# A change to a kernel

A Trainium2 kernel in raw Bass. Each change is traced through the code before it is run; then its result is given, and at the end why.

## The inputs

From the reference program:

~~~python
D_MODEL = 1024
BATCH = 1
SEQ = 512
DEPTH = 1
GRID_W = 64
CTX_LEN = 256
HEAD_DIM = 64
ATT_W = D_MODEL // 2
NA_HEADS = ATT_W // HEAD_DIM
NA_ROWS_MAX = 8
NA_COLS = 16
NA_QCOLS = 16
SG_W = D_MODEL // 4
SG_GROUPS = 4
SG_CHUNK = 128
CV_W = D_MODEL // 4
CV_GROUPS = 4
CV_KERNEL = 31
MIX_W = ATT_W + SG_W + CV_W
N_IN = 3 * ATT_W + 2 * SG_W + 2 * CV_W
D_FF = 256 * ((8 * D_MODEL // 3 + 255) // 256)
FFN_KERNEL = 3
EPS = 1e-6
NEG_INF = -1e30
ATT_HEADS = 8
ATT_WIDTH = ATT_HEADS * HEAD_DIM
CONV_GROUPS = 8
CONV_WIDTH = D_MODEL - ATT_WIDTH
CONV_K = 3
FFN_CONV_K = 3
D_FF_2 = 2816
Q_BLOCK = 128
RMS_EPS = 1e-6
IN_COLS = 3 * ATT_WIDTH + 3 * CONV_WIDTH + 2 * D_MODEL
IN_SPLITS = (ATT_WIDTH, 2 * ATT_WIDTH, 3 * ATT_WIDTH,
             3 * ATT_WIDTH + CONV_WIDTH, 3 * ATT_WIDTH + 2 * CONV_WIDTH,
             3 * ATT_WIDTH + 3 * CONV_WIDTH, 3 * ATT_WIDTH + 3 * CONV_WIDTH + D_MODEL)
_drawn_inputs = setup_inputs
def setup_inputs(seed=0):
    out = dict(first_inputs(seed))
    for name, value in second_inputs(seed + 1).items():
        if name != "x":
            out[name + "_2"] = value
    return out
def setup_inputs(seed=0):
    import zlib
    import numpy as np
    out = dict(_drawn_inputs(seed))
    spreads = {}
    factors = {'norm1_g': 2.992,
     'na_rpb': 4.91,
     'sg_norm_g': 6.116,
     'sg_norm_b': 8.0,
     'sg_b': 3.152,
     'cv_b': 8.0,
     'cv_norm_g': 18.297,
     'cv_norm_b': 40.027,
     'ffn_conv_b': 21.477,
     'norm2_g': 6.006}
    for name, (base, spread) in spreads.items():
        noise = np.random.default_rng([zlib.crc32(name.encode()), seed]).standard_normal(out[name].shape)
        drawn = base * np.exp(spread * noise) if base else spread * noise
        out[name] = __import__('jax').numpy.asarray(drawn.astype(out[name].dtype))
    for name, factor in factors.items():
        out[name] = (out[name] * factor).astype(out[name].dtype)
    return out
~~~

## The kernel

This version passes the check below. Parts that the changes do not touch are left out, as marked.

~~~python
from contextlib import ExitStack
import numpy as np
import concourse.bass as bass
from concourse import mybir
from concourse.alu_op_type import AluOpType as ALU
F32 = mybir.dt.float32
F32R = mybir.dt.float32r
ACT = mybir.ActivationFunctionType
AX = mybir.AxisListType
P = 128
D = 1024
KC = D // P
T = 512
TT = T // P
CTX = 256
CT = CTX // P
HD = 64
HEADS = 8
ATT = HEADS * HD
AC = ATT // P
# ... lines 21 to 25 left out
PAD = TAPS // 2
DFF = 2816
FC = DFF // P
GRID_W = 64
ROWS = T // GRID_W
WIN = 16
# ... lines 32 to 34 left out
SPAN_START = [min(max(WIN * b - WIN // 2, 0), GRID_W - SPAN) for b in range(CBLK)]
SPAN_OFFS = sorted({SPAN_START[b] - WIN * b for b in range(CBLK)}, reverse=True)
SCALE = HD ** -0.5
# ... lines 38 to 58 left out
_at = 0
for _name, _n in CONST_SIZES:
    CONSTS[_name] = (_at, _n)
# ... lines 62 to 67 stand in the diff
OUT_SPLIT = 6
EARLY = 7
# ... lines 70 to 75 stand in the diff
    def __init__(self, io):
        self.io, self.load, self.tile_load, self.where, self.first, self.n_rows = io, [], [], [], {}, EARLY_ROWS
    def row(self):
        self.load.append(("row", self.io["ada_rows"][self.n_rows, :, :], SLOT, self.n_rows))
# ... lines 80 to 85 left out
    def block(self, group, name, o):
        w = self.io[name]
        at = 0
        for n in split_sizes(w.shape[2]):
            self.tile(group, w[o, :, at:at + n, :], n * P, at, n)
            at += n
# ... lines 92 to 94 left out
def load_order(io):
# ... lines 96 to 111 left out
    l.tile("last", io["w_out_last"][:, :], OUT_SPLIT * P, 0, OUT_SPLIT)
# ... lines 113 to 118 left out
    for o in range(KC):
        l.block("down", "w_ffn_down", o)
    for o in range(2 * AC):
# ... lines 122 to 131 stand in the diff
    for o in range(KC):
        l.block("out2", "w_out2", o)
    for f in range(FC):
        l.block("up2", "w_up2", f)
        l.block("up2", "w_up2", FC + f)
# ... lines 137 to 139 left out
ROUND_WEIGHTS = [1.2] * 4 + [1.05] * 8 + [0.8] * 6
def mixer_order(first):
    fill, turn = [], [0]
# ... lines 143 to 147 left out
    def block(group, kind="product", chunks=KC):
        b = bank()
        return [(1.0, (kind, group, first[group], j, b, j == chunks - 1)) for j in range(chunks)]
    def keys(c):
        own = block(f"k{c}")
# ... lines 153 to 156 left out
    k2 = keys(2)
    fill += k2[:4] + [(0.8, ("sg_turn", 0, other(k2[0][1][4])))] + k2[4:]
    q2 = block("q2")
# ... lines 160 to 172 left out
    total, done, order, at = sum(w for w, _ in fill), 0.0, [step for _, step in first_of_all], 0
    weights = sum(ROUND_WEIGHTS)
# ... lines 175 to 191 left out
    for i in range(pairs + 2):
        if i < pairs:
            fill_until(f"q{i // CBLK}")
            order.append(("scores", i))
        fill_to(i, 0.55)
        if 1 <= i <= pairs:
            order.append(("turn", i - 1))
        fill_to(i, 1.0)
# ... lines 200 to 205 stand in the diff
            return stack.enter_context(nc.sbuf_tensor(name, shape, dt))
        def semaphore(name):
            return whole.enter_context(nc.semaphore(name))
        x = sb(whole, "x_res", [P, KC, T])
        h_hi = sb(whole, "h_hi", [P, KC, T], F32R)
        h_lo = sb(whole, "h_lo", [P, KC, T], F32R)
        cols = sb(whole, "cols_sb", [P, N_COLUMNS])
        consts = sb(whole, "consts_sb", [P, N_CONSTS])
# ... lines 214 to 217 left out
        normed = sb(whole, "normed", [P, 2, T])
        exact = sb(whole, "exact", [P, 2, T])
        small = sb(whole, "small", [P, TT])
        std = sb(whole, "std", [P, 2 * TT])
        rstd = sb(whole, "rstd", [P, 2 * TT])
        raw = sb(whole, "raw_w", [P, RAW, SLOT])
# ... lines 224 to 232 stand in the diff
            with ExitStack() as mixer:
                mods = sb(mixer, "mods", [P, KC, 4])
                gains = sb(mixer, "gains", [P, KC, 2])
                k_loc = sb(mixer, "k_loc", [P, AC, T])
                q_loc = sb(mixer, "q_loc", [P, AC, T])
# ... lines 238 to 259 left out
            with ExitStack() as ffn:
                a_hi = sb(ffn, "a_hi", [P, FC, T], F32R)
                a_lo = sb(ffn, "a_lo", [P, FC, T], F32R)
        with ExitStack() as branch:
            att_hi = sb(branch, "att_hi", [P, AC, T], F32R)
# ... lines 265 to 280 stand in the diff
                y_buf = sb(merge, "y_buf", [P, KC, T])
                pairs = sb(merge, "square_pairs", [P, 4, T])
        with ExitStack() as ffn2:
# ... lines 284 to 286 left out
        def col(name, i=0):
            at = COLUMNS[name][0] + i
            return cols[:, at:at + 1]
# ... lines 290 to 292 left out
        def const(name):
            at, n = CONSTS[name]
            return consts[:, at:at + n]
        identity = const("identity")
# ... lines 297 to 301 left out
        sums, means, square_sums, stds, sg_factors = (stats[:, n * TT:(n + 1) * TT] for n in range(5))
        probs, probs_t = (squares, normed), (exact, probs_more)
        early = [v_mid[:, 0:2, :], q_loc[:, 0:2, :], q_loc[:, 2:4, :], sg_out[:, :, :], sg_v[:, :, :], v_ctx[:, :, :], probs_more[:, :, :]]
# ... lines 305 to 311 stand in the diff
            return a.rearrange("p (g r c) -> p r g c", r=ROWS, c=GROUP)
        def rows_of(a):
            return a.rearrange("p (r g c) -> p r g c", r=ROWS, c=GROUP)
        low, high = slice(0, P // 2), slice(P // 2, P)
        loads = load_order(io)
# ... lines 317 to 323 stand in the diff
        s_early = [semaphore(f"in_early{i}") for i in range(EARLY)]
        s_x = [semaphore(f"in_x{i}") for i in range(KC // 2)]
        s_raw = [semaphore(f"in_raw{i}") for i in range(RAW)]
        s_hi = semaphore("tile_hi")
        s_lo = semaphore("tile_ready")
        s_used = semaphore("tile_used")
        s_cleared, s_modulation, s_ada_sums, s_selected = (semaphore(n) for n in ("cleared", "ada_tile", "ada_sums", "ada_selected"))
        s_row = semaphore("ada_row")
        s_ones, s_pads, s_silu_c, s_silu_row = (semaphore(n) for n in ("ones", "pads", "silu_c", "silu_row"))
        s_own = semaphore("vector_own")
        s_own_act = semaphore("scalar_own")
# ... lines 335 to 342 left out
        norm_sems = [[semaphore(f"norm{i}_{n}") for n in NORM_COUNTS] for i in range(2)]
# ... lines 344 to 362 left out
        h_ctx.plain, h_ctx.exact, h_ctx.hi, h_ctx.lo = (Count(semaphore(f"context_{n}"), 0) for n in ("plain", "exact", "hi", "lo"))
        s_factor, s_factor_ctx, s_xn, s_mods, s_gains, s_mod = (
            semaphore(n) for n in ("factor", "factor_ctx", "x_normed", "mods", "gains", "mod"))
        s_cv_gate, s_cv_in, s_tap_v = (semaphore(n) for n in ("cv_gate", "cv_in", "tap_v"))
        s_gelu_v, s_gelu_u, s_sg_turned, s_sg_copied, s_sg_centred, s_sg_root, s_sg_ready, s_sg_mixed, s_sg_done = (
            semaphore(n) for n in ("gelu_v", "gelu_u", "sg_turned", "sg_copied", "sg_centred", "sg_root", "sg_ready",
                                   "sg_mixed", "sg_done"))
        s_k_sum, s_k, s_v_sum, s_v, s_q = (semaphore(n) for n in ("k_sum", "k", "v_sum", "v", "q"))
        s_scores, s_max, s_exp, s_recip, s_probs, s_over, s_copied, s_values = (
            semaphore(n) for n in ("scores", "max", "exp", "recip", "probs", "over", "copied", "values"))
        s_gmean, s_gsquare, s_gcentred, s_groot, s_gfactor, s_gspread, s_gnorm, s_cv_out = (
            semaphore(n) for n in ("g_mean", "g_square", "g_centred", "g_root", "g_factor", "g_spread", "g_norm", "cv_out"))
        s_att, s_mix_hi, s_mix_lo, s_x1, s_late = (semaphore(n) for n in ("att", "mix_hi", "mix_lo", "x1", "late_out"))
        s_up_centre, s_up_conv, s_up_silu, s_up_act, s_a_hi, s_a_lo = (
# ... lines 377 to 384 stand in the diff
            semaphore(n) for n in ("gate_a", "gate_c", "gated_a", "gated_c", "merged", "m_hi", "m_lo"))
        s_y, s_yn, s_x2_v, s_x2_p, s_pair = (semaphore(n) for n in ("y", "y_normed", "x2_v", "x2_p", "pair"))
        s_up2_centre, s_up2_conv, s_up2_gelu, s_up2_act, s_a2_hi, s_a2_lo = (
            Count(sem, FC) for sem in (s_up_centre, s_up_conv, s_up_silu, s_up_act, s_a_hi, s_a_lo))
        s_y2_half, s_last, s_last_sq, s_last_add, s_last_sum, s_last_root, s_last_f, s_last_spread = (
            semaphore(n) for n in ("y2_half", "last", "last_square", "last_add", "last_sum", "last_root", "last_factor",
# ... lines 391 to 393 left out
        def by_engine(k, vector, pool):
            if k in POOL_CHUNKS:
                return pool, POOL_CHUNKS.index(k) + 1
# ... lines 397 to 413 stand in the diff
        FINAL_ORDER = (OUT_SPLIT, *range(OUT_SPLIT), OUT_SPLIT + 1)
        ADA_BANKS = (4, 5, 4, NORM_BANKS[0])
        LATE_BANKS = (1, 2, 3, 4, 1, 2, 3)
        TAP_PRODUCTS = 124
        PAIRS = [(c, b) for c in range(AC) for b in range(CBLK)]
        def tensor_program(e):
            freed = {}
            def free(b):
                if b in freed:
                    e.wait_ge(*freed[b])
# ... lines 424 to 430 left out
            def linear_steps(t, n_tiles, b, src_hi, src_lo, ready=None, need=None):
                for i in range(n_tiles):
                    k0, count, _ = loads.where[t + i]
# ... lines 434 to 445 left out
            def linear(*of, **more):
                for _ in linear_steps(*of, **more):
                    pass
# ... lines 449 to 709 left out
                hi, lo = tile_of(W["last"])
# ... lines 711 to 753 left out
            for i in range(4):
                k0, count, _ = loads.where[W["v2"] + i]
                hi, lo = tile_of(W["v2"] + i)
                for t, b in enumerate(v_banks):
                    if i == 0:
                        free(b)
                    for j in range(count):
                        k, w, tok = k0 + j, slice(j * ATT, (j + 1) * ATT), slice(t * P, (t + 1) * P)
                        done = product(bank[b][:, :], h_hi[:, k, tok], h_lo[:, k, tok], hi[:, w], lo[:, w], k == 0, k == KC - 1)
                    if t == TT - 1:
                        done.then_inc(s_used, 1)
                    elif i == 3:
                        done.then_inc(s_v2_sum, 1)
# ... lines 767 to 851 stand in the diff
                if o >= 2:
                    linear(W["out2"] + o, 1, b, m_hi, m_lo)
                freed[b] = (s_y, o + 1)
# ... lines 855 to 859 left out
            for k in range(KC):
# ... lines 861 to 868 left out
                done.then_inc(n_four.sum.sem, 1)
# ... lines 870 to 921 left out
        def scalar_program(e):
            kept = 0
            def prepare(upto):
                nonlocal kept
                for t in range(kept, min(upto, N_TILES)):
                    i, n = loads.tile_load[t], loads.where[t][2]
                    e.wait_ge(s_raw[i % RAW], 16 * (i // RAW + 1))
                    if t >= KEPT:
                        e.wait_ge(s_used, t - KEPT + 1)
                    e.activation(w_hi[:, t % KEPT, 0:n], raw[:, i % RAW, 0:n], ACT.Copy).then_inc(s_hi, 1)
                kept = max(kept, upto)
# ... lines 933 to 940 left out
            def split_hi(src, dst, done):
                e.activation(dst, src, ACT.Copy).then_inc(done, 1)
# ... lines 943 to 1141 left out
            for k in range(KC):
# ... lines 1143 to 1149 left out
                e.activation(h_hi[:, k, :], normed[:, k % 2, :], ACT.Identity, scale=gain[:, k:k + 1],
                             bias=mod[:, 3 * KC + k:3 * KC + k + 1]).then_inc(h_two.hi.sem, 1)
            for f in range(FC):
# ... lines 1153 to 1157 left out
                e.activation(y, bank[b][:, :], ACT.Identity, scale=col("ffn_conv_w", 3 * f + 1),
                             bias=col("ffn_conv_b", f)).then_inc(s_up_centre, 1)
# ... lines 1160 to 1171 left out
            e.activation(small[:, 0:TT], small[:, 0:TT], ACT.Sqrt, scale=1.0 / D).then_inc(n_three.root.sem, 1)
            root(n_final, TT)
            for k in range(KC):
                e.wait_ge(*h_three.plain.at(k + 1))
                if k == 0:
                    e.wait_ge(s_used, W["up"] + 2 * FC)
                split_hi(exact[:, k % 2, :], h_hi[:, k, :], h_three.hi.sem)
            prepare(W["qk2"] + 3)
# ... lines 1180 to 1186 stand in the diff
                e.wait_ge(s_used, W["qk2"] + c + 1)
                dst, scale = (q2[:, c, :], SCALE) if c < AC else (k2[:, c - AC, :], 1.0)
                e.activation(dst, bank[(turn + c) % 6][:, :], ACT.Copy, scale=scale).then_inc(s_qk2, 1)
            turn = (turn + 2 * AC) % 6
            prepare(W["v2"] + 6)
            for t in range(TT):
                if t < TT - 1:
                    e.wait_ge(s_v2_sum, t + 1)
                else:
# ... lines 1196 to 1234 stand in the diff
                    e.activation(exact[:, c % 2, :], normed[:, c % 2, :], ACT.Copy,
                                 scale=col("conv_mix_w_2", 3 * c + 2)).then_inc(s_cc_centre, 1)
# ... lines 1237 to 1271 stand in the diff
                b = (turn + o) % 6
                square(n_post, o, bank[b][:, :], exact[:, 0, :], squares[:, (o - 1) % 2, :])
                e.activation(y_buf[:, o, :], bank[b][:, :], ACT.Copy).then_inc(s_y, 1)
# ... lines 1275 to 1277 left out
            for k in range(KC):
                e.wait_ge(*x2_by(k))
                if k >= 4:
                    e.wait_ge(*n_four.sum.at((k - 4) // 2 + 1))
                e.activation(pairs[:, k % 4, :], x[:, k, :], ACT.Square).then_inc(n_four.square.sem, 1)
            root(n_four, TT, KC // 2 + 1)
            for k in range(KC):
                e.wait_ge(*h_four.plain.at(k + 1))
                split_hi(exact[:, k % 2, :], h_hi[:, k, :], h_four.hi.sem)
# ... lines 1287 to 1324 left out
        def vector_program(e):
            kept = own = taps = rows_done = 0
            def low(upto):
                nonlocal kept
                for t in range(kept, min(upto, N_TILES)):
                    i, n, s = loads.tile_load[t], loads.where[t][2], t % KEPT
                    e.wait_ge(s_hi, t + 1)
                    e.tensor_tensor(w_lo[:, s, 0:n], raw[:, i % RAW, 0:n], w_hi[:, s, 0:n].bitcast(F32),
                                    ALU.subtract).then_inc(s_lo, 1)
                kept = max(kept, upto)
            def step(instruction):
                nonlocal own
                own += 1
                instruction.then_inc(s_own, 1)
            def then():
                e.wait_ge(s_own, own)
# ... lines 1341 to 1655 left out
            e.tensor_tensor(small[:, 0:TT], bank[n_three.bank][:, 0:TT], small[:, 0:TT], ALU.add).then_inc(s_n3_both, 1)
# ... lines 1657 to 1659 left out
            def third_lo(k):
                e.wait_ge(*h_three.hi.at(k + 1))
                e.tensor_tensor(h_lo[:, k, :], exact[:, k % 2, :], h_hi[:, k, :].bitcast(F32), ALU.subtract).then_inc(h_three.lo.sem, 1)
            e.wait_ge(s_mod, 5)
            e.wait_ge(*n_three.spread.at(1))
            for k in range(KC):
                if k >= 2:
                    e.wait_ge(*h_three.lo.at(k - 1))
                e.scalar_tensor_tensor(out=exact[:, k % 2, :], in0=x[:, k, :], scalar=gain[:, k:k + 1], in1=bank[n_three.bank][:, :],
                                       op0=ALU.mult, op1=ALU.mult).then_inc(h_three.plain.sem, 1)
                if k >= 1:
                    third_lo(k - 1)
            third_lo(KC - 1)
            low(W["qk2"] + 3)
            e.wait_ge(*n_final.spread.at(1))
# ... lines 1675 to 1764 stand in the diff
                    add(n_post, o - 1, exact[:, 0, :], squares[:, (o - 2) % 2, :])
            turn = (turn + KC) % 6
            low(W["up2"] + 2)
# ... lines 1768 to 1770 left out
            for k in range(KC):
                e.scalar_tensor_tensor(out=y_buf[:, k, :], in0=y_buf[:, k, :], scalar=col("norm_mix_post_2", k),
                                       in1=bank[n_post.bank][:, :], op0=ALU.mult, op1=ALU.mult).then_inc(s_yn, 1)
                if k not in POOL_CHUNKS:
                    e.wait_ge(s_yn, k + 1)
                    e.tensor_tensor(x[:, k, :], x[:, k, :], y_buf[:, k, :], ALU.add).then_inc(s_x2_v, 1)
            reciprocal_root(n_four, TT)
            def fourth_lo(k):
                e.wait_ge(*h_four.hi.at(k + 1))
                e.tensor_tensor(h_lo[:, k, :], exact[:, k % 2, :], h_hi[:, k, :].bitcast(F32), ALU.subtract).then_inc(h_four.lo.sem, 1)
# ... lines 1781 to 1790 left out
            for f in range(FC):
                u, y = normed[:, f % 2, :], exact[:, f % 2, :]
                for n, dst in enumerate((u, y)):
                    src, w = bank[(turn + 2 * f + n) % 6][:, :], 3 * (n * FC + f)
# ... lines 1795 to 1935 left out
    per = SLOT // n
# ... lines 1937 to 1942 left out
    tri = -(i[:, None] >= i[None, :]).astype(np.float32)
    causal = np.where(i[:, None] < i[None, :], 0.0, NEG)
    selector = np.zeros((P, 4))
    for part in range(4):
# ... lines 1947 to 2008 left out
def kernel(**inputs):
# ... lines 2010 to 2013 left out
    io = {name: nc.dram_tensor(f"in_{name}", a.shape, mybir.dt.from_np(a.dtype), kind="ExternalInput").ap()
# ... lines 2015 to 2020 left out
~~~

## The check

Each version is built for the chip and then run in the instruction-level simulator with its race detector on. The run must end, and the outputs must be finite and agree with the reference within bounds. A version can fail by a data race, a semaphore race, a deadlock, NaN or inf, wrong values, a read of memory that it has not written, or a refusal by the build. The simulator fills memory that was never written with NaN and refuses most reads of bytes that still belong to an earlier tile.

## Change 1, to the kernel above

~~~diff
--- before.py
+++ after.py
@@ -62,6 +62,7 @@
     _at += _n
 N_CONSTS = _at
 KEPT = 3
+STICK = 5
 RAW = 3
 NORM_BANKS = (6, 7)
 OUT_ORDER = [0, 1, 4, 5, 6, 7, 2, 3]
@@ -70,6 +71,7 @@
 ADA_TILES = 16
 EARLY_ROWS = KC
 ROWS_BEFORE_NORM2 = 3 * KC
+BETWEEN = [step for c in range(AC) for step in (("conv", c, 0), ("conv", c, 1), ("gate", 2 * c), ("conv", c, 2), ("gate", 2 * c + 1))]
 def split_sizes(kc):
     return [kc] if kc <= KC else [8, 7, 7]
 class Loads:
@@ -122,10 +124,12 @@
         l.block("qk2", "w_qk2", o)
     for t in range(4):
         l.wide("v2", "w_v2", t)
-    for o in range(3 * AC):
-        l.block("conv", "w_conv3", o)
+    for kind, *of in BETWEEN:
+        if kind == "conv":
+            l.block("between", "w_conv3", 3 * of[0] + of[1])
+        else:
+            l.block("between", "w_gates2", of[0])
     for o in range(KC):
-        l.block("merge", "w_gates2", o)
         l.block("merge", "w_gates2", KC + o)
         l.block("merge", "w_att2", o)
         l.block("merge", "w_convb2", o)
@@ -200,6 +204,20 @@
         if i >= 2:
             order.append(("values", i - 2))
     return order
+def stick_order():
+    order, at = [("between", 0)], 1
+    for c in range(AC):
+        order.append(("scores", c))
+        if c:
+            order.append(("values", c - 1))
+        for n in range(4 if c < AC - 1 else 3):
+            order.append(("between", at))
+            at += 1
+            if n < 2:
+                order.append(("split", c, n))
+        order += [("sums", c), ("between", at)]
+        at += 1
+    return order + [("values", AC - 1)]
 def two_blocks(nc, io, out):
     with ExitStack() as whole:
         def sb(stack, name, shape, dt=F32):
@@ -224,9 +242,9 @@
         w_hi = sb(whole, "w_hi", [P, KEPT, SLOT], F32R)
         w_lo = sb(whole, "w_lo", [P, KEPT, SLOT], F32R)
         silu_c = sb(whole, "silu_c", [P, KC, 2])
-        pairs_of_banks = [whole.enter_context(nc.psum_tensor(f"banks{b}", [P, 2, T], F32)) for b in (0, 2, 4, 6)]
-        bank = [pairs_of_banks[b // 2][:, b % 2, :] for b in range(8)]
-        score_banks, turned_banks = pairs_of_banks[0], pairs_of_banks[1]
+        banks = whole.enter_context(nc.psum_tensor("banks", [P, 8, T], F32))
+        bank = [banks[:, b, :] for b in range(8)]
+        score_banks, turned_banks = banks[:, 0:2, :], banks[:, 2:4, :]
         with ExitStack() as modulated:
             silu_row = sb(modulated, "silu_row", [P, D])
             mod_raw = sb(modulated, "mod_raw", [P, 4 * KC])
@@ -265,16 +283,17 @@
             att_lo = sb(branch, "att_lo", [P, AC, T], F32R)
             cnv_hi = sb(branch, "cnv_hi", [P, AC, T], F32R)
             cnv_lo = sb(branch, "cnv_lo", [P, AC, T], F32R)
-            NZ = sum(T - P * j for j in range(TT))
+            gates = sb(branch, "gates", [P, KC, T])
             with ExitStack() as stick:
                 q2 = sb(stick, "q2", [P, AC, T])
                 k2 = sb(stick, "k2", [P, AC, T])
                 v2 = sb(stick, "v2", [P, TT, ATT])
-                z = sb(stick, "z", [P, 3, NZ])
-                sp = sb(stick, "sp", [P, 2, NZ])
-                sp_hi = sb(stick, "sp_hi", [P, 2, NZ], F32R)
-                sp_lo = sb(stick, "sp_lo", [P, 2, NZ], F32R)
-                minus = sb(stick, "minus", [P, 2 * P], F32R)
+                weight = sb(stick, "weight", [P, STICK, T])
+                sp_hi = sb(stick, "sp_hi", [P, STICK, T], F32R)
+                with ExitStack() as undivided:
+                    sp = sb(undivided, "sp", [P, STICK, T])
+                sp_lo = sb(stick, "sp_lo", [P, STICK, T], F32R)
+                minus = sb(stick, "minus", [P, 4 * P], F32R)
             with ExitStack() as merge:
                 m_hi = sb(merge, "m_hi", [P, KC, T], F32R)
                 m_lo = sb(merge, "m_lo", [P, KC, T], F32R)
@@ -305,7 +324,7 @@
         early = [slot.rearrange("p a b -> p (a b)") for slot in early]
         ada_sums = cv_scratch[:, :, 0:2 * P]
         factor, factor_ctx = cv_acc[:, 0, :], sg_square[:, :]
-        all_, tri = minus[:, 0:P], minus[:, P:2 * P]
+        all_, tri, hidden, same = (minus[:, n * P:(n + 1) * P] for n in range(4))
         def x_normed(k):
             return (k_loc if k < KC // 2 else v_loc)[:, k % (KC // 2), :]
         def grid_of(a):
@@ -317,7 +336,7 @@
         W = loads.first
         N_TILES = len(loads.tile_load)
         row_load = [i for i, entry in enumerate(loads.load) if entry[0] == "row"]
-        MIXER = mixer_order(W)
+        MIXER, STEPS = mixer_order(W), stick_order()
         s_c, s_cols, s_consts, s_crow, s_xc, s_sg_small, s_vmid, s_out = (
             semaphore(f"in_{n}") for n in ("c", "cols", "consts", "crow", "xc", "sg_small", "vmid", "out"))
         s_bias = [semaphore(f"in_bias{i}") for i in range(2)]
@@ -377,8 +396,8 @@
             semaphore(n) for n in ("up_centre", "up_conv", "up_silu", "up_act", "a_hi", "a_lo"))
         s_x1f, s_x1n = semaphore("x1_ffn"), semaphore("x1_normed")
         s_minus, s_qk2, s_v2_sum, s_v2 = (semaphore(n) for n in ("minus", "qk2", "v2_sum", "v2"))
-        s_zsum, s_zd, s_zo, s_zmin, s_zexp, s_zln, s_sp, s_zall, s_zw, s_zexpw, s_zval = (
-            semaphore(f"stick_{n}") for n in ("scores", "diag", "off", "min", "exp", "ln", "sp", "sums", "w", "weights", "values"))
+        s_zsum, s_zabs, s_zexp, s_zln, s_spf, s_sp, s_zall, s_zexpw, s_zval, s_gate_raw = (
+            semaphore(f"stick_{n}") for n in ("scores", "abs", "exp", "ln", "softplus", "sp", "sums", "weights", "values", "gate"))
         s_cc, s_ccx, s_cc_centre, s_ccb, s_cnv_hi, s_cnv_lo, s_att_hi, s_att_lo = (
             semaphore(n) for n in ("cc", "ccx", "cc_centre", "ccb", "cnv_hi", "cnv_lo", "att_hi", "att_lo"))
         s_gate_a, s_gate_c, s_ga, s_gc, s_m_sum, s_m_hi, s_m_lo = (
@@ -397,17 +416,13 @@
             return vector, k + 1 - sum(c < k for c in POOL_CHUNKS)
         def x2_by(k):
             return by_engine(k, s_x2_v, s_x2_p)
-        DIAG = [slice(j * P, (j + 1) * P) for j in range(TT)]
-        OFF_AT = [T, T + 3 * P, T + 5 * P]
-        def off(j, q_from, q_to=TT):
-            return slice(OFF_AT[j] + (q_from - j - 1) * P, OFF_AT[j] + (q_to - j - 1) * P)
-        PARTS = [(0, slice(0, T), 0), (1, slice(T, T + 3 * P), 0), (1, slice(T + 5 * P, NZ), 3 * P),
-                 (2, slice(T + 3 * P, T + 5 * P), 0)]
-        def place(columns):
-            for n, part, at in PARTS:
-                if part.start <= columns.start and columns.stop <= part.stop:
-                    return n, slice(columns.start - part.start + at, columns.stop - part.start + at)
-        VALUES_BANK, BETWEEN_BANK = NORM_BANKS
+        STICK_PARTS = (slice(0, 2), slice(2, STICK))
+        def stick_place(n, j):
+            return {0: (n, 0), 1: (2 + n, 0), 2: (4, n * 2 * P), 3: (2 + n, 3 * P)}[j]
+        def stick_columns(n, j, t=None):
+            b, at = stick_place(n, j)
+            return b, slice(at + ((j if t is None else t) - j) * P, at + (TT - j) * P)
+        VALUES_BANK, BETWEEN_BANKS = STICK, NORM_BANKS
         HALF = T // 2
         HALVES = [slice(0, HALF), slice(HALF, T)]
         NT = TT // 2
@@ -767,85 +782,78 @@
             for t, b in enumerate(v_banks):
                 freed[b] = (s_v2, t + 1)
             turn = (turn + TT) % 6
-            def convolved():
-                for c in range(AC):
-                    for n, reader in enumerate(((s_cc, c + 1), (s_ccx, c + 1), (s_ccb, c + 1))):
-                        linear(W["conv"] + 3 * c + n, 1, BETWEEN_BANK, h_hi, h_lo)
-                        freed[BETWEEN_BANK] = reader
-                        yield
-            def stick_scores(h):
-                c, part = h // 2, slice((h % 2) * HD, (h % 2 + 1) * HD)
+            def between(i):
+                b = BETWEEN_BANKS[i % 2]
+                kind, *of = BETWEEN[i]
+                linear(W["between"] + i, 1, b, h_hi, h_lo)
+                freed[b] = (s_gate_raw, of[0] + 1) if kind == "gate" else ((s_cc, s_ccx, s_ccb)[of[1]], of[0] + 1)
+            def stick_scores(c):
+                e.wait_ge(s_minus, 2)
                 e.wait_ge(s_qk2, AC + c + 1)
-                for b in (0, 1, 2):
+                for b in range(STICK):
                     free(b)
+                    if b < 2:
+                        e.matmul(bank[b][:, 0:P], same, hidden, start=True, stop=False, skip_group_check=True)
+                    else:
+                        blocks_of = bank[b].rearrange("p (t q) -> p t q", t=TT)[:, 0:TT:(2 if b == 4 else 3), :]
+                        e.matmul(blocks_of, same, hidden.unsqueeze(1).to_broadcast([P, 2, P]), start=True, stop=False,
+                                 skip_group_check=True)
+                for n, j in ((0, 0), (1, 0), (0, 1), (1, 1), (0, 2), (1, 3), (0, 3), (1, 2)):
+                    part = (low, high)[n]
+                    b, columns = stick_columns(n, j)
+                    done = e.matmul(bank[b][:, columns], k2[part, c, j * P:(j + 1) * P], q2[part, c, j * P:T], start=False, stop=True,
+                                    skip_group_check=True)
+                    if (n, j) in ((0, 0), (1, 0), (0, 3), (1, 2)):
+                        done.then_inc(s_zsum, 1)
+            def add_up(b, columns, minus_what, src, src_columns):
+                e.matmul(bank[b][:, columns], minus_what, sp_hi[:, src, src_columns], start=False, stop=False, skip_group_check=True)
+                return e.matmul(bank[b][:, columns], minus_what, sp_lo[:, src, src_columns], start=False, stop=True, skip_group_check=True)
+            def stick_sums(c):
+                every = slice(0, T)
+                e.wait_ge(s_sp, 4 * c + 2)
+                for b in (0, 1):
+                    add_up(b, every, tri, b, every)
+                e.wait_ge(s_sp, 4 * c + 4)
+                for b in (2, 3, 4):
+                    add_up(b, every, tri, b, every)
+                for blocks_of in ((1, 2), (0,)):
+                    for j in blocks_of:
+                        for n in range(2):
+                            for i in range(j + 1, TT):
+                                done = add_up(*stick_columns(n, j, i), all_, *stick_columns(n, i))
+                    done.then_inc(s_zall, 1)
+                for b in range(STICK):
+                    freed[b] = (s_zexpw, 2 * c + (2 if b < 2 else 1))
+            def stick_values(c):
+                free(VALUES_BANK)
+                e.wait_ge(s_zexpw, 2 * c + 2)
+                e.wait_ge(s_v2, TT)
                 for j in range(TT):
-                    keys = k2[part, c, j * P:(j + 1) * P]
-                    done = e.matmul(bank[0][:, DIAG[j]], keys, q2[part, c, j * P:(j + 1) * P], start=True, stop=True)
-                    if j < TT - 1:
-                        n, at = place(off(j, j + 1))
-                        done = e.matmul(bank[n][:, at], keys, q2[part, c, (j + 1) * P:T], start=True, stop=True)
-                done.then_inc(s_zsum, 1)
-                freed[0], freed[1], freed[2] = (s_zd, h + 1), (s_zo, 3 * h + 2), (s_zo, 3 * h + 3)
-            def add_up(dst, minus_what, v, columns, first, last):
-                e.matmul(dst, minus_what, sp_hi[:, v, columns], start=first, stop=False)
-                return e.matmul(dst, minus_what, sp_lo[:, v, columns], start=False, stop=last)
-            def stick_weights(h):
-                v = h % 2
-                e.wait_ge(s_sp, 2 * h + 2)
-                e.wait_ge(s_minus, 1)
-                for b in (3, 4, 5):
-                    free(b)
-                add_up(bank[3][:, :], tri, v, slice(0, T), True, True)
-                for j in range(TT - 1):
-                    own = off(j, j + 1)
-                    n, at = place(own)
-                    add_up(bank[3 + n][:, at], tri, v, own, True, False)
-                    for i in range(j + 1, TT):
-                        if i < TT - 1:
-                            n, at = place(off(j, i + 1))
-                            add_up(bank[3 + n][:, at], all_, v, off(i, i + 1), False, False)
-                        n, at = place(off(j, i, i + 1))
-                        done = add_up(bank[3 + n][:, at], all_, v, DIAG[i], False, i == TT - 1)
-                done.then_inc(s_zall, 1)
-                freed[3], freed[4], freed[5] = (s_zw, 4 * h + 1), (s_zw, 4 * h + 3), (s_zw, 4 * h + 4)
-            def stick_values(h):
-                c, p0, u, ob = h // 2, (h % 2) * HD, h % 3, VALUES_BANK
-                e.wait_ge(s_zexpw, h + 1)
-                e.wait_ge(s_v2, TT)
-                if h % 2 == 0:
-                    free(ob)
-                for j in range(TT):
-                    v = v2[:, j, h * HD:(h + 1) * HD]
-                    done = e.matmul(bank[ob][p0:p0 + HD, DIAG[j]], v, z[:, u, DIAG[j]], start=(j == 0), stop=(j == TT - 1),
-                                    skip_group_check=True)
-                    if j < TT - 1:
-                        done = e.matmul(bank[ob][p0:p0 + HD, (j + 1) * P:T], v, z[:, u, off(j, j + 1)], start=False, stop=False,
-                                        skip_group_check=True)
-                done.then_inc(s_zval, 1)
-                if h % 2:
-                    freed[ob] = (s_att_lo, c + 1)
-            filler = convolved()
-            for h in range(HEADS + 2):
-                if h < HEADS:
-                    stick_scores(h)
-                if 2 <= h:
-                    stick_weights(h - 2)
-                next(filler, None)
-                if h in (0, HEADS):
-                    next(filler, None)
-                if 2 <= h:
-                    stick_values(h - 2)
-            for _ in filler:
-                pass
+                    for n, part in enumerate((low, high)):
+                        h = 2 * c + n
+                        b, columns = stick_columns(n, j)
+                        done = e.matmul(bank[VALUES_BANK][part, j * P:T], v2[:, j, h * HD:(h + 1) * HD], weight[:, b, columns],
+                                        start=(j == 0), stop=(j == TT - 1), skip_group_check=True)
+                        if j == TT - 1:
+                            done.then_inc(s_zval, 1)
+                freed[VALUES_BANK] = (s_att_lo, c + 1)
+            for kind, *of in STEPS:
+                if kind == "between":
+                    between(*of)
+                elif kind == "scores":
+                    stick_scores(*of)
+                elif kind == "sums":
+                    stick_sums(*of)
+                elif kind == "values":
+                    stick_values(*of)
             for o in range(KC):
-                t = W["merge"] + 4 * o
-                b = [(turn + 4 * o + n) % 6 for n in range(4)]
+                t = W["merge"] + 3 * o
+                b = [(turn + 3 * o + n) % 6 for n in range(3)]
                 linear(t, 1, b[0], h_hi, h_lo)
-                linear(t + 1, 1, b[1], h_hi, h_lo)
-                linear(t + 2, 1, b[2], att_hi, att_lo, s_att_lo if o == 0 else None)
-                linear(t + 3, 1, b[3], cnv_hi, cnv_lo, s_cnv_lo if o == 0 else None)
-                freed[b[0]], freed[b[1]], freed[b[2]], freed[b[3]] = (s_gate_a, o + 1), (s_gate_c, o + 1), (s_ga, o + 1), (s_gc, o + 1)
-            turn = (turn + 4 * KC) % 6
+                linear(t + 1, 1, b[1], att_hi, att_lo, s_att_lo if o == 0 else None)
+                linear(t + 2, 1, b[2], cnv_hi, cnv_lo, s_cnv_lo if o == 0 else None)
+                freed[b[0]], freed[b[1]], freed[b[2]] = (s_gate_c, o + 1), (s_ga, o + 1), (s_gc, o + 1)
+            turn = (turn + 3 * KC) % 6
             side_by_side(W["out2"], (turn, (turn + 1) % 6), m_hi, m_lo, s_m_lo)
             for o in range(KC):
                 b = (turn + o) % 6
@@ -1180,7 +1188,8 @@
             e.wait_ge(s_consts, 16)
             e.wait_ge(s_used, W["down"] + 3 * KC)
             at = CONSTS["minus_ones"][0]
-            e.activation(minus[:, :], consts[:, at:at + 2 * P], ACT.Copy).then_inc(s_minus, 1)
+            e.activation(minus[:, 0:3 * P], consts[:, at:at + 3 * P], ACT.Copy).then_inc(s_minus, 1)
+            e.activation(same, identity, ACT.Copy).then_inc(s_minus, 1)
             turn = (2 + 2 * FC + KC) % 6
             for c in range(2 * AC):
                 prepare(W["qk2"] + c + (3 if c < 2 else 3))
@@ -1196,39 +1205,38 @@
                     e.wait_ge(s_used, W["v2"] + 4)
                 e.activation(v2[:, t, :], bank[(turn + t) % 6][:, :], ACT.Copy).then_inc(s_v2, 1)
             turn = (turn + TT) % 6
-            def stick_scores(h):
-                u, v = h % 3, h % 2
-                e.wait_ge(s_zsum, h + 1)
-                if h >= 3:
-                    e.wait_ge(s_zval, h - 2)
-                for n, part, at in PARTS[1:]:
-                    e.activation(z[:, u, part], bank[n][:, at:at + part.stop - part.start], ACT.Copy).then_inc(s_zo, 1)
-                e.wait_ge(s_zmin, h + 1)
-                e.activation(sp[:, v, :], sp[:, v, :], ACT.Exp).then_inc(s_zexp, 1)
-            def stick_weights(h):
-                u = h % 3
-                e.wait_ge(s_zw, 4 * h + 4)
-                e.activation(z[:, u, :], z[:, u, :], ACT.Exp).then_inc(s_zexpw, 1)
-            def stick_logarithm(h):
-                v = h % 2
-                e.wait_ge(s_zexp, h + 1)
-                e.activation(sp[:, v, :], sp[:, v, :], ACT.Ln, bias=col("one")).then_inc(s_zln, 1)
-            def stick_values(h):
-                if h % 2:
-                    e.wait_ge(s_zval, h + 1)
-                    split_hi(bank[VALUES_BANK][:, :], att_hi[:, h // 2, :], s_att_hi)
+            def stick_scores(c):
+                for n, part in enumerate(STICK_PARTS):
+                    e.wait_ge(s_zsum, 4 * c + 2 * n + 2)
+                    if c:
+                        e.wait_ge(s_zall, 2 * c)
+                    e.activation(sp[:, part, :], banks[:, part, :], ACT.Abs).then_inc(s_zabs, 1)
+                    e.wait_ge(s_zabs, 2 * c + n + 1)
+                    e.activation(sp[:, part, :], sp[:, part, :], ACT.Exp, scale=-1.0).then_inc(s_zexp, 1)
+                for n, part in enumerate(STICK_PARTS):
+                    e.wait_ge(s_zexp, 2 * c + n + 1)
+                    e.activation(sp[:, part, :], sp[:, part, :], ACT.Ln, bias=col("one")).then_inc(s_zln, 1)
+            def stick_weights(c):
+                for n, part in ((0, STICK_PARTS[1]), (1, STICK_PARTS[0])):
+                    e.wait_ge(s_zall, 2 * c + n + 1)
+                    if c:
+                        e.wait_ge(s_zval, 2 * c)
+                    e.activation(weight[:, part, :], banks[:, part, :], ACT.Exp).then_inc(s_zexpw, 1)
+            def stick_values(c):
+                e.wait_ge(s_zval, 2 * c + 2)
+                split_hi(bank[VALUES_BANK][:, :], att_hi[:, c, :], s_att_hi)
             def between(i):
-                c, n = i // 3, i % 3
-                if c >= AC:
-                    return
-                t = W["conv"] + i
+                t, b = W["between"] + i, BETWEEN_BANKS[i % 2]
+                kind, c, *n = BETWEEN[i]
                 prepare(t + 3)
                 e.wait_ge(s_used, t + 1)
-                if n == 0:
+                if kind == "gate":
+                    e.activation(gates[:, c, :], bank[b][:, :], ACT.Copy).then_inc(s_gate_raw, 1)
+                elif n[0] == 0:
                     if c >= 2:
                         e.wait_ge(s_ccb, c - 1)
-                    e.activation(normed[:, c % 2, :], bank[BETWEEN_BANK][:, :], ACT.Copy).then_inc(s_cc, 1)
-                elif n == 1:
+                    e.activation(normed[:, c % 2, :], bank[b][:, :], ACT.Copy).then_inc(s_cc, 1)
+                elif n[0] == 1:
                     e.wait_ge(s_ccx, c + 1)
                     if c >= 2:
                         e.wait_ge(s_cnv_lo, c - 1)
@@ -1237,35 +1245,28 @@
                 else:
                     e.wait_ge(s_ccb, c + 1)
                     split_hi(exact[:, c % 2, :], cnv_hi[:, c, :], s_cnv_hi)
-            i = 0
-            for h in range(HEADS + 2):
-                if h < HEADS:
-                    stick_scores(h)
-                if 2 <= h:
-                    stick_weights(h - 2)
-                if h < HEADS:
-                    stick_logarithm(h)
-                for _ in range(2 if h in (0, HEADS) else 1):
-                    between(i)
-                    i += 1
-                if 2 <= h:
-                    stick_values(h - 2)
-            while i < 3 * AC:
-                between(i)
-                i += 1
+            for kind, *of in STEPS:
+                if kind == "between":
+                    between(*of)
+                elif kind == "scores":
+                    stick_scores(*of)
+                elif kind == "sums":
+                    stick_weights(*of)
+                elif kind == "values":
+                    stick_values(*of)
             for o in range(KC):
-                t, u, y = W["merge"] + 4 * o, normed[:, o % 2, :], exact[:, o % 2, :]
-                b = [(turn + 4 * o + n) % 6 for n in range(4)]
-                prepare(t + 6)
+                t, u, y = W["merge"] + 3 * o, gates[:, o, :], exact[:, o % 2, :]
+                prepare(t + 5)
+                e.wait_ge(s_gate_raw, o + 1)
+                e.activation(u, u, ACT.Sigmoid).then_inc(s_gate_a, 1)
                 e.wait_ge(s_used, t + 1)
                 if o >= 2:
-                    e.wait_ge(s_m_lo, o - 1)
-                e.activation(u, bank[b[0]][:, :], ACT.Sigmoid).then_inc(s_gate_a, 1)
-                e.wait_ge(s_used, t + 2)
-                e.activation(y, bank[b[1]][:, :], ACT.Sigmoid).then_inc(s_gate_c, 1)
+                    e.wait_ge(s_m_sum, o - 1)
+                e.activation(y, bank[(turn + 3 * o) % 6][:, :], ACT.Sigmoid).then_inc(s_gate_c, 1)
+                prepare(t + 6)
                 e.wait_ge(s_m_sum, o + 1)
                 split_hi(u, m_hi[:, o, :], s_m_hi)
-            turn = (turn + 4 * KC) % 6
+            turn = (turn + 3 * KC) % 6
             for o in range(KC):
                 prepare(min(W["out2"] + o + 3, W["up2"] + 1))
                 e.wait_ge(s_used, W["out2"] + o + 1)
@@ -1675,90 +1676,66 @@
             for k in range(KC):
                 e.scalar_tensor_tensor(out=x[:, k, :], in0=x[:, k, :], scalar=col("final_norm_g", k), in1=bank[n_final.bank][:, :],
                                        op0=ALU.mult, op1=ALU.mult).then_inc(s_x1n, 1)
-            low(W["conv"] + 2)
+            low(W["between"] + 2)
             turn = (turn + 2 * AC + TT) % 6
-            def stick_scores(h):
-                u = h % 3
-                hidden = const("causal_neg").unsqueeze(1).to_broadcast([P, TT, P])
-                e.wait_ge(s_zsum, h + 1)
-                if h >= 3:
-                    e.wait_ge(s_zval, h - 2)
-                e.tensor_tensor(z[:, u, 0:T].rearrange("p (t q) -> p t q", t=TT), bank[0][:, :].rearrange("p (t q) -> p t q", t=TT),
-                                hidden, ALU.add).then_inc(s_zd, 1)
-                e.wait_ge(s_zd, h + 1)
-                e.wait_ge(s_zo, 3 * h + 3)
-                e.scalar_tensor_tensor(out=sp[:, h % 2, :], in0=z[:, u, :], scalar=-1.0, in1=z[:, u, :], op0=ALU.mult,
-                                       op1=ALU.min).then_inc(s_zmin, 1)
-            def stick_weights(h):
-                u = h % 3
-                e.wait_ge(s_zall, h + 1)
-                for n, part, at in PARTS:
-                    e.tensor_tensor(z[:, u, part], z[:, u, part], bank[3 + n][:, at:at + part.stop - part.start],
-                                    ALU.add).then_inc(s_zw, 1)
-            def stick_softplus(h):
-                u, v = h % 3, h % 2
-                e.wait_ge(s_zln, h + 1)
-                step(e.scalar_tensor_tensor(out=sp[:, v, :], in0=z[:, u, :], scalar=0.0, in1=sp[:, v, :], op0=ALU.max, op1=ALU.add))
-                then()
-                if h >= 2:
-                    e.wait_ge(s_zall, h - 1)
-                e.tensor_copy(sp_hi[:, v, :], sp[:, v, :]).then_inc(s_sp, 1)
-                e.wait_ge(s_sp, 2 * h + 1)
-                e.tensor_tensor(sp_lo[:, v, :], sp[:, v, :], sp_hi[:, v, :].bitcast(F32), ALU.subtract).then_inc(s_sp, 1)
+            def stick_scores(c):
+                for n, part in enumerate(STICK_PARTS):
+                    e.wait_ge(s_zln, 2 * c + n + 1)
+                    e.scalar_tensor_tensor(out=sp[:, part, :], in0=banks[:, part, :], scalar=0.0, in1=sp[:, part, :], op0=ALU.max,
+                                           op1=ALU.add).then_inc(s_spf, 1)
+            def stick_split(c, n):
+                part = STICK_PARTS[n]
+                e.wait_ge(s_spf, 2 * c + n + 1)
+                e.tensor_copy(sp_hi[:, part, :], sp[:, part, :]).then_inc(s_sp, 1)
+                e.wait_ge(s_sp, 4 * c + 2 * n + 1)
+                e.tensor_tensor(sp_lo[:, part, :], sp[:, part, :], sp_hi[:, part, :].bitcast(F32), ALU.subtract).then_inc(s_sp, 1)
+            def stick_values(c):
+                e.wait_ge(s_att_hi, c + 1)
+                e.tensor_tensor(att_lo[:, c, :], bank[VALUES_BANK][:, :], att_hi[:, c, :].bitcast(F32), ALU.subtract).then_inc(s_att_lo, 1)
             def between(i):
-                c, n = i // 3, i % 3
-                if c >= AC:
-                    return
+                t, b = W["between"] + i, BETWEEN_BANKS[i % 2]
+                kind, c, *n = BETWEEN[i]
                 u, y = normed[:, c % 2, :], exact[:, c % 2, :]
-                low(W["conv"] + i + 3)
-                if n == 1:
+                low(t + 3)
+                if kind == "conv" and n[0] == 1:
                     e.wait_ge(s_cc, c + 1)
-                    e.wait_ge(s_used, W["conv"] + i + 1)
-                    e.tensor_tensor(u, bank[BETWEEN_BANK][:, :], u, ALU.mult).then_inc(s_ccx, 1)
+                    e.wait_ge(s_used, t + 1)
+                    e.tensor_tensor(u, bank[b][:, :], u, ALU.mult).then_inc(s_ccx, 1)
                     e.wait_ge(s_cc_centre, c + 1)
                     step(before(u, y, col("conv_mix_w_2", 3 * c), 2))
                     then()
                     step(before(u, y, col("conv_mix_w_2", 3 * c + 1), 1))
-                elif n == 2:
-                    e.wait_ge(s_used, W["conv"] + i + 1)
+                elif kind == "conv" and n[0] == 2:
+                    e.wait_ge(s_used, t + 1)
                     then()
-                    e.tensor_tensor(y, bank[BETWEEN_BANK][:, :], y, ALU.mult).then_inc(s_ccb, 1)
+                    e.tensor_tensor(y, bank[b][:, :], y, ALU.mult).then_inc(s_ccb, 1)
                     e.wait_ge(s_cnv_hi, c + 1)
                     e.tensor_tensor(cnv_lo[:, c, :], y, cnv_hi[:, c, :].bitcast(F32), ALU.subtract).then_inc(s_cnv_lo, 1)
-            def stick_values(h):
-                if h % 2:
-                    c = h // 2
-                    e.wait_ge(s_att_hi, c + 1)
-                    e.tensor_tensor(att_lo[:, c, :], bank[VALUES_BANK][:, :], att_hi[:, c, :].bitcast(F32), ALU.subtract).then_inc(s_att_lo, 1)
-            i = 0
-            for h in range(HEADS + 2):
-                if h < HEADS:
-                    stick_scores(h)
-                if 2 <= h:
-                    stick_weights(h - 2)
-                if 1 <= h <= HEADS:
-                    stick_softplus(h - 1)
-                for _ in range(2 if h in (0, HEADS) else 1):
-                    between(i)
-                    i += 1
-                if 2 <= h:
-                    stick_values(h - 2)
+            for kind, *of in STEPS:
+                if kind == "between":
+                    between(*of)
+                elif kind == "scores":
+                    stick_scores(*of)
+                elif kind == "split":
+                    stick_split(*of)
+                elif kind == "values":
+                    stick_values(*of)
             for o in range(KC):
-                t, u, y = W["merge"] + 4 * o, normed[:, o % 2, :], exact[:, o % 2, :]
-                b = [(turn + 4 * o + n) % 6 for n in range(4)]
+                t, u, y = W["merge"] + 3 * o, gates[:, o, :], exact[:, o % 2, :]
+                low(t + 5)
+                e.wait_ge(s_gate_a, o + 1)
+                e.wait_ge(s_used, t + 2)
+                e.tensor_tensor(u, bank[(turn + 3 * o + 1) % 6][:, :], u, ALU.mult).then_inc(s_ga, 1)
+                e.wait_ge(s_gate_c, o + 1)
+                e.wait_ge(s_used, t + 3)
+                e.tensor_tensor(y, bank[(turn + 3 * o + 2) % 6][:, :], y, ALU.mult).then_inc(s_gc, 1)
                 low(t + 6)
-                e.wait_ge(s_gate_a, o + 1)
-                e.wait_ge(s_used, t + 3)
-                e.tensor_tensor(u, bank[b[2]][:, :], u, ALU.mult).then_inc(s_ga, 1)
-                e.wait_ge(s_gate_c, o + 1)
-                e.wait_ge(s_used, t + 4)
-                e.tensor_tensor(y, bank[b[3]][:, :], y, ALU.mult).then_inc(s_gc, 1)
                 e.wait_ge(s_ga, o + 1)
                 e.wait_ge(s_gc, o + 1)
                 e.tensor_tensor(u, u, y, ALU.add).then_inc(s_m_sum, 1)
                 e.wait_ge(s_m_hi, o + 1)
                 e.tensor_tensor(m_lo[:, o, :], u, m_hi[:, o, :].bitcast(F32), ALU.subtract).then_inc(s_m_lo, 1)
-            turn = (turn + 4 * KC) % 6
+            turn = (turn + 3 * KC) % 6
             for o in range(KC):
                 low(min(W["out2"] + o + 3, W["up2"] + 1))
                 if o >= 2:
~~~

### Trace

1. The hunks in order.
 - `STICK = 5`; `BETWEEN` lists 20 tiles (12 convolution, 8 gate). `load_order` emits group "between", and "merge" keeps three tiles per `o`.
 - `stick_order` gives one step list to the three engines.
 - PSUM becomes one `banks` tensor [P, 8, T].
 - SBUF: `gates` is added; `weight`, `sp_hi`, `sp`, `sp_lo` become [P, 5, T]; `sp` closes before `sp_lo` opens; `minus` is 4P wide.
 - Semaphores `s_zabs`, `s_spf`, `s_gate_raw` arrive; `s_zd`, `s_zo`, `s_zmin`, `s_zw` go.
 - `stick_place` and `stick_columns` replace `off` and `place`; values move to bank 5, between-products to banks 6 and 7.
 - Tensor, scalar and vector programs are rewritten for head pairs; merge turns by 3 per `o`.

2. Tile order. `stick_order` emits between 0, then for c=0 between 1 to 4, sums, 5; c=1: 6 to 9, sums, 10; c=2: 11 to 14, sums, 15; c=3: 16, 17, 18, sums, 19. That is 20 indices, equal to `len(BETWEEN)`, in load order. Convolution c, product n reads `3 * of[0] + of[1]`; gates 0..7 come in order, so `(s_gate_raw, of[0] + 1)` counts correctly. All three programs walk `STEPS`.

3. Space. Old stick: q2, k2, v2 24 KiB, z 15, sp, sp_hi, sp_lo 30, minus 1: 70 KiB. New: 24 + weight 10 + sp_hi 10 + the shared sp/sp_lo 10 + minus 2 = 56, plus gates 16 = 72. Merge holds 16+16+16+8 = 56, plus gates 72. Growth is 2 KiB; constant and column widths are left out, so the total cannot be formed.

4. Aliased bytes. From the branch base: att and cnv 0 to 32 KiB, gates 32 to 48, q2 48, k2 56, v2 64, weight 72, sp_hi 82, sp/sp_lo 92, minus 102 to 104. `a_hi`, `a_lo`, behind `silu_row` and `mod_raw`, cover about 4 to 92. The `minus` copies wait `s_used, W["down"] + 3 * KC`, the last down product, and the other writes come later. `m_hi` (over q2, k2) and `m_lo` (over v2, weight) are written only after merge products that follow every stick matmul in PE order, and the Trainium skill (TensorE) states matmuls complete in program order.

5. Does `sp_lo` over `sp` destroy data? `tensor_copy(sp_hi, sp)` completes before `s_sp` reaches 4c+2n+1; then `sp_lo = sp - sp_hi` runs element over same element and shape. The next pair's Abs into `sp` waits `s_zall, 2 * c`, two increments per pair, the second after all sums of pair c-1, so PE has read `sp_hi` and `sp_lo`. Vector's next `sp_hi` write is downstream through `s_zln`. Closed.

6. Constants. `minus[:, 0:3 * P]` copies three blocks from "minus_ones"; the third must be `causal_neg`. `CONST_SIZES` is left out; the builder computes `tri`, then `causal`, then `selector`, which fits. `same` is filled from `identity`; PE waits `s_minus, 2`.

7. Score layout. Places: j=0 at (n, 0), 512 wide; j=1 at (2+n, 0), 384; j=3 at (2+n, 384), 128; j=2 at (4, 256n), 256. Every column of banks 0 to 4 is owned once. The hidden mask goes to columns 0:128 of banks 0 and 1, blocks 0 and 3 of banks 2 and 3 (step 3), blocks 0 and 2 of bank 4 (step 2): exactly the diagonal blocks.

8. Does one `start=True` per bank suffice? The Trainium skill (PSUM) says `first_mm` clears the bits of the whole 2 KiB bank and later matmuls add where set, overwrite where clear. Bank 2: mask sets 0:128 and 384:512; the j=1 product adds in 0:128 and overwrites 128:384; j=3 adds. Bank 4 likewise. All 128 partitions are written, so no stale bits.

9. Do different row groups meet in a bank? Head 0 uses partitions 0..63, head 1 64..127. The order is banks 0, 1, 2, 3, 4, 3, 2, 4. Banks 2 and 3 are each revisited by the same half. Bank 4 gets (0,2), then (1,2) two matmuls later, with (0,3) of the first half between them on the same row group. The skill wants row tiles kept apart; (1,2) cannot precede (0,3), which queues behind (0,2) in the same rows. Only a drain overlap stays conceivable, and consecutive matmuls never share the bank from different halves.

10. Softplus. `s_zsum` rises four per c; ACT waits 4c+2 for banks 0, 1 and 4c+4 for 2 to 4. Abs, exp(-|z|), ln(1+e), then vector adds max(z, 0) from one PSUM input. PE's `add_up` waits `s_sp` 4c+2 for banks 0, 1 and 4c+4 for the rest, after both readers. A masked entry gives exp 0, ln 0, max 0; its weight exp is 0, no inf.

11. Sums. `tri` covers every column of five banks. For n, j=0, i=1: destination columns 128:512 of bank n, source (2+n, 0:384), both 384. j=1, i=3: 256:384 of bank 2+n, source 384:512, both 128. j=2, i=3: for n=1, bank 4 384:512, 128 wide. The first `s_zall` comes after blocks 1 and 2, when banks 2 to 4 are finished; ACT then exponentiates those while PE writes banks 0, 1. `freed` is 2c+1 for banks 2..4 and 2c+2 for 0, 1, matching the order of the two `s_zexpw` increments.

12. Values. Bank 5 was last a v2 bank (turn 2, banks 2..5). Each half starts at j=0 in quadrants 0-1 or 2-3; clearing is per written quadrant, so interleaving heads is safe. `s_zval` rises two per c; ACT waits 2c+2, weight overwrites wait 2c, and the next pair waits `s_att_lo`.

13. Banks 6 and 7. Bank 6 between(0) is a new early write; could `n_three` still be read there? Vector's split of tile between 0 comes from `low(W["between"] + 2)`, issued after the x multiplications, and PE needs that tile's `s_lo`; VectorE is strict FIFO. Afterwards between(i) frees the reader of i-2: i=5 waits `s_ccb` 1, i=6 waits `s_gate_raw` 2. Closed.

14. Deadlock in the stick loop. ACT `prepare(t + 3)` at between(i) needs `s_used` up to t, i.e. the previous product. Vector's scores(c) waits ACT logs, which wait PE scores(c), which wait weights(c-1), already issued by ACT. No cycle.

15. Merge prefetch. `prepare(t + 5)` requires `s_used` t+2, so tile t+1 before this `o`'s sigmoid. PE's tile t+1 needs att (done), its low part (through t+2 from the previous `low`, or for o=0 through merge+1 from between 19), and a bank freed two trips earlier. `prepare(t + 6)` needs tile t+2, whose low part vector's `low(t + 5)` gives for o=0, and the previous trip's `low(t + 6)` otherwise, without waiting for a gate of this `o`. Closed for o=0 and o=7 (out2+3).

16. Scratch in merge. `exact[:, 0]` at o=0 was last read by vector's cnv_lo of c=2, ahead of `s_ccx` 4 that ACT awaited. `exact[:, 1]` at o=1 follows `s_m_sum` 1, later than cnv_lo of c=3. From o=2 the wait is `s_m_sum, o - 1`. `gates` has one slot per o. Turn goes 0 + 24 = 0 mod 6 in all three programs.

17. Weighing. No fault is found. The riskiest new access is `sp_lo` written over `sp` and rewritten by ACT for the next pair; `e.wait_ge(s_zall, 2 * c)` closes it. Residual risk lies in the unseen constant order, the 2 KiB of growth and bank 4's two row halves. The version should pass.

Verdict before the run: it passes the check (chance of passing: 82 in 100).

### Result

The version failed with a data race.

~~~text
PsumBankConflict: PSUM bank conflict (core 0): PE WRITE(banks) and the earlier PE WRITE(banks) both use PSUM bank 4, partitions 0-31, and nothing orders them: the earlier instruction is PE instruction #3242 and engine PE is only synchronized with PE instructions through #3202. PSUM collision: two Tensor Engine matmuls from different row tiles (stationary operands at SBUF partitions 0 and 64, tiling mode 64x128) write the same PSUM bank quadrant (partitions 0-127 and 0-127) without ordering. The PE array runs different row tiles of one tiling mode concurrently; on trn2 this is NRT error 1004 (PSUM_COLLISION) at 4 or more fp32 columns per matmul and silently wrong sums at 1-2 columns.
Prior Instruction I-4097 :  PE Matmult out=[dt.float32@banks_set+2048:[[4096, 128], [1, 256]]] in=[dt.float32@q2_set+256:[[2048, 64], [1, 256]], dt.float32@k2_set+256:[[2048, 64], [1, 128]]] start_tensor_calc=False stop_tensor_calc=True tile_size=(64, 128) tile_position=(0, 0) 
Current Instruction I-4100 :  PE Matmult out=[dt.float32@banks_set+2304:[[4096, 128], [1, 256]]] in=[dt.float32@q2_set+131328:[[2048, 64], [1, 256]], dt.float32@k2_set+131328:[[2048, 64], [1, 128]]] start_tensor_calc=False stop_tensor_calc=True tile_size=(64, 128) tile_position=(64, 0)  update:S[stick_scores]++1
~~~

## Trying a fix

Both instructions are PE writes from `stick_scores(0)`. Prior I-4097 writes `banks_set+2048`, bank 4 column 0 (4 * 512), from `q2_set+256`: (n, j) = (0, 2), tile_position (0, 0). Current I-4100 writes +2304, column 256, from +131328 = 64 * 2048 + 256: (1, 2), tile_position (64, 0). The change's `stick_place` puts both heads' j=2 blocks in bank 4. Step 9 saw this pair but trusted the intervening (1, 3) and (0, 3) matmuls. Queue order does not separate row tiles; PE needs a completion wait. The low half's last product, (0, 3), already raises `s_zsum` to 4c+3, and it follows (0, 2) on the same row tile, so waiting for that count before (1, 2) suffices and no count moves. Banks 0 to 3 each receive products of one head only; sums and values contract over all 128 rows.

~~~diff
--- before.py
+++ after.py
@@ -800,4 +800,6 @@
                                  skip_group_check=True)
                 for n, j in ((0, 0), (1, 0), (0, 1), (1, 1), (0, 2), (1, 3), (0, 3), (1, 2)):
+                    if (n, j) == (1, 2):
+                        e.wait_ge(s_zsum, 4 * c + 3)
                     part = (low, high)[n]
                     b, columns = stick_columns(n, j)
~~~

Before (1, 2) only (0, 0), (1, 0) and (0, 3) of this pair can have raised `s_zsum`, so 4c+3 proves all three complete and (0, 2) with them. All are issued earlier, so PE cannot deadlock, and readers keep their counts. The detector might not carry (0, 3)'s completion back to (0, 2). The run stopped in the first pair, so later sums, aliased `sp_lo`, merge and left-out constants remain less tested. Chance of passing: 77 in 100.

The patched version passed the check.

The run confirms that the wait for `s_zsum` at 4c+3 orders the two bank 4 writes for the check; the doubt that (0, 3) might not cover (0, 2) did not come true. The patch cures the fault, though it was not run on a chip. It waits for slightly more than the pair needs and gives up any overlap of (1, 2) with (0, 3). The packed banks and the head pairs stay, and the printed code shows no other place to mend.

## Why change 1 failed

The Trainium skill on PSUM decides it: different row tiles may not access one bank at the same time, and software must synchronize them. Before the change, `free(b)` made each head's scores wait for the readers of the previous head's banks.

Whether a chip would be harmed is unclear: (0, 3) lies between, so any overlap may be only in the drain. Where it occurs, the skill gives error 1004 at four or more fp32 columns.

The trace in hindsight. Step 9 went wrong. It found the right pair and the right rule, then closed the point with "(1,2) cannot precede (0,3), which queues behind (0,2) in the same rows" and "consecutive matmuls never share the bank from different halves". Start order was taken for ordering of the PSUM writes, although the step itself left a drain overlap conceivable. The rule covers any two row tiles of one tiling mode on a bank quadrant, not only consecutive matmuls.

The printed loop over the eight products holds no `wait_ge`, so the lack of order was visible. The step also miscounted: (1, 2) comes three matmuls after (0, 2), with (1, 3) and (0, 3) between them. The patched version keeps that order of products and passes with the wait alone.

Step 17 then ranked the `sp_lo` reuse as riskiest and reduced this pair to residual risk. Step 12 is a different case: its `low` and `high` choose output partitions, so the halves fall in different quadrants.

To carry over. When matmuls from different row tiles of one tiling mode, such as stationary operands that start at partitions 0 and 64, write the same quadrant of one PSUM bank, look, before the second, for a wait that can pass only once the first is complete, or an explicit drain; disjoint columns or other matmuls between them are not a synchronization.
